# A change to a kernel

A Trainium2 kernel in raw Bass. Each change is traced through the code before it is run; then its result is given, and at the end why.

## The inputs

From the reference program:

~~~python
D_MODEL = 1024
BATCH = 1
SEQ = 512
DEPTH = 1
D_MIX = D_MODEL
D_S5 = D_MIX // 2
S5_GROUP = 16
N_S5_GROUPS = D_S5 // S5_GROUP
S5_STATE = 64
D_GDN = D_MIX - D_S5
GDN_HEAD_DIM = 128
N_GDN_HEADS = D_GDN // GDN_HEAD_DIM
CONV_WIDTH = 4
CHUNK = 64
D_IN = D_S5 + 4 * D_GDN + 2 * N_GDN_HEADS
N_EXPERT_GROUPS = 4
EXPERTS_PER_GROUP = 8
N_EXPERTS = N_EXPERT_GROUPS * EXPERTS_PER_GROUP
TOP_K_IN_GROUP = 2
D_EXPERT = D_MODEL // 4
N_MOD = 6
EPS = 1e-6
DEPTH_2 = 2
N_META = 16
BLOCK = 128
PAD = BLOCK - N_META
D_RNN = D_MODEL
LRU_BLOCKS = 8
LRU_BS = D_RNN // LRU_BLOCKS
LRU_C = 8.0
CONV_A = 4
N_Q_HEADS = 16
N_KV_HEADS = 2
HEAD_DIM = 64
Q_PER_KV = N_Q_HEADS // N_KV_HEADS
WINDOW = 128
Q_DIM = N_Q_HEADS * HEAD_DIM
KV_DIM = N_KV_HEADS * HEAD_DIM
EVEN_IN = 2 * D_RNN + Q_DIM + 2 * KV_DIM
EVEN_MIX = D_RNN + Q_DIM
D_SSM = 2 * D_MODEL
SSD_HEADDIM = 64
SSD_HEADS = D_SSM // SSD_HEADDIM
SSD_GROUPS = 8
SSD_HPG = SSD_HEADS // SSD_GROUPS
SSD_STATE = 128
CONV_C = 4
def setup_inputs(seed=0):
    out = dict(first_inputs(seed))
    for name, value in second_inputs(seed + 1).items():
        if name != "x":
            out[name + "_2"] = value
    return out
def setup_inputs(seed=0):
    import zlib
    import numpy as np
    out = dict(_drawn_inputs(seed))
    spreads = {}
    factors = {'norm1_g': 3.403,
     'lam_re': 64.0,
     'log_step': 101.464,
     's5_b_re': 158.568,
     's5_b_im': 150.832,
     's5_c_re': 167.456,
     's5_c_im': 157.536,
     'w_glu': 2.837,
     'b_glu': 64.0,
     'gdn_norm_g': 3.889,
     'l0_lru_b_a_2': 33.578,
     'l0_lru_b_x_2': 8.0,
     'l0_ffn_conv_b_2': 5.375,
     'l1_ssm_conv_b_2': 7.726,
     'l1_ffn_conv_b_2': 8.0,
     'norm2_g': 6.214,
     'lam_im': 35.304}
    for name, (base, spread) in spreads.items():
        noise = np.random.default_rng([zlib.crc32(name.encode()), seed]).standard_normal(out[name].shape)
        drawn = base * np.exp(spread * noise) if base else spread * noise
        out[name] = jnp.asarray(drawn.astype(out[name].dtype))
    for name, factor in factors.items():
        out[name] = (out[name] * factor).astype(out[name].dtype)
    return out
~~~

## The kernel

This version passes the check below. Parts that the changes do not touch are left out, as marked.

~~~python
from contextlib import ExitStack
import numpy as np
import concourse.bass as bass
from concourse import mybir
F32 = mybir.dt.float32
I32 = mybir.dt.int32
U32 = mybir.dt.uint32
ALU = mybir.AluOpType
ACT = mybir.ActivationFunctionType
AX = mybir.AxisListType.X
P = 128
WORK = 30720
# ... lines 13 to 15 left out
META = 16
T2 = SEQ + META
HALF = T2 // 2
# ... lines 19 to 22 left out
CHUNKS = SEQ // P
LEVELS = 7
EXPERTS = 32
GROUPS = 4
# ... lines 27 to 29 left out
MSTEPS = [0, 0, 0, 0] + 6 * [1, 0, 0] + [1, 1]
MSLOTS = 6
MPAIR, MWHICH, MSLOT, MBEFORE, MLOADS = [], [], [], [], []
# ... lines 33 to 50 left out
HEAD = 64
Q_TILES = Q_HEADS * HEAD // P
FF = 2816 // P
SSD_X = 16
SSD_G = 8
SSD_H = 32
CH2 = [(0, META)] + [(META + P * i, P) for i in range(4)]
WSLOTS = 4
UNIT = 16 * P
# ... lines 60 to 87 left out
PARAMS = [("c", 8), ("b_ada", 48), ("norm1_g", 8), ("norm2_g", 8), ("normf_g", 8), ("s5_d", 4), ("b_glu", 4),
# ... lines 89 to 92 left out
          ("pre2", 8), ("post2", 8), ("ssm_w", 128), ("ssm_b", 32), ("gate_norm", 16), ("d_skip", 16),
          ("dt_bias2", 32), ("a_log2", 32), ("fpre2", 8), ("fpost2", 8), ("fw2", 132), ("fb2", 44)]
PCOL, _n = {}, 0
for _name, _w in PARAMS:
    PCOL[_name] = _n
# ... lines 98 to 104 stand in the diff
    CCOL[_name] = _n
    _n += _w
NCON = _n
FAR = 1e30
def shape_constants():
    out = np.zeros((P, NCON), np.float32)
    def put(name, a):
        out[:, CCOL[name]:CCOL[name] + a.shape[-1]] = a
# ... lines 113 to 123 left out
    put("dist0", np.concatenate([far(i >= m, i - m)], 1))
    own = far(i >= j, i - j)
    put("dist1", np.concatenate([np.minimum(META + i - m, P).astype(np.float32), own], 1))
    dist = i + P - band
    put("dist2", np.concatenate([np.full((P, META), float(P), np.float32), far((dist >= 0) & (dist < P), dist)], 1))
# ... lines 129 to 134 stand in the diff
    put("out_at", (2 * token + np.arange(2 * CHUNKS)[None, :] // CHUNKS - NOWHERE).astype(np.float32))
    put("eps", np.full((P, 1), EPS, np.float32))
    return out
def program(nc, a):
    with ExitStack() as ctx:
# ... lines 140 to 142 left out
        def sem(name):
            if name not in sems:
                sems[name] = ctx.enter_context(nc.semaphore(name))
            return sems[name]
# ... lines 147 to 151 left out
        sq = sb("sq", 2, T2)
        rs = sb("rs", T2)
# ... lines 154 to 157 left out
        ps = ctx.enter_context(nc.psum_tensor("ps", [P, 8, 512], F32))
        def at(off, *shape):
            n = int(np.prod(shape))
            v = work[:, off:off + n]
            if len(shape) == 1:
                return v
            names = " ".join(f"d{i}" for i in range(len(shape)))
            return v.rearrange(f"p ({names}) -> p {names}", **{f"d{i}": s for i, s in enumerate(shape)})
        def pcol(name, i=0, n=1):
            return par[:, PCOL[name] + i:PCOL[name] + i + n]
        def ccol(name, i=0, n=1):
            return con[:, CCOL[name] + i:CCOL[name] + i + n]
        ident, ones, upto, eps = ccol("ident", 0, P), ccol("ones", 0, P), ccol("upto", 0, P), ccol("eps")
        def pair(q, half=0, n=512):
# ... lines 172 to 174 left out
        def halves(x):
            return x.rearrange("p (s n) -> p s n", s=2)
# ... lines 177 to 219 left out
        mw = [at(3 * UNIT * n, 3 * UNIT) for n in (1, 2, 3, 0)]
# ... lines 221 to 235 left out
        r32 = [at(R0 + 144 + 128 * n, CHUNKS, EXPERTS) for n in range(6)]
# ... lines 237 to 266 left out
        z2 = at(0, SSD_X, T2)
        xbc = at(8448, SSD_X + 2 * SSD_G, T2)
        st2 = at(25344, SSD_H, HEAD)
# ... lines 270 to 276 stand in the diff
        eg2 = [at_u(1024 + 512 * n, 512).rearrange("p (h n) -> p h n", h=4) for n in range(2)]
# ... lines 278 to 285 stand in the diff
            def load_unit(n, slot, waits=True):
                if waits:
                    name, count = ENDED[n - WSLOTS]
                    sp.wait_ge(sem(name), count)
                sp.dma_start(ring[:, slot, :], a["stream"][n]).then_inc(sem(f"unit_loaded{slot}"), 16)
# ... lines 291 to 294 left out
            def stream_rest(stage):
                n0, units = U0[stage] + WSLOTS, dict((s[0], s[1]) for s in STAGES)[stage] - WSLOTS
                trips = max(units, 0) // WSLOTS
                if trips > 1 and stage != "in1":
                    per = ENDED[n0][1] - ENDED[n0 - WSLOTS][1]
                    with sp.Fori(0, trips) as i:
                        for j in range(WSLOTS):
                            slot = (n0 + j) % WSLOTS
                            sp.wait_ge(sem("tile_done"), i * per + ENDED[n0 + j - WSLOTS][1])
                            sp.dma_start(ring[:, slot, :], a["stream"][i * WSLOTS + (n0 + j)]
                                         ).then_inc(sem(f"unit_loaded{slot}"), 16)
# ... lines 306 to 309 left out
            sp.dma_start(par[:, :], a["params"]).then_inc(sem("inputs_loaded"), 16)
            sp.dma_start(con[:, :], a["consts"]).then_inc(sem("inputs_loaded"), 16)
            sp.dma_start(h[:, :, META:T2], a["x_fm"]).then_inc(sem("inputs_loaded"), 16)
            stream_first("mod1")
            sp.dma_start(s5w, a["s5"]).then_inc(sem("weights_loaded"), 16)
            sp.dma_start(wgate, a["w_gates"].rearrange("p (k n) -> p k n", k=DT)).then_inc(sem("weights_loaded"), 16)
            sp.dma_start(wrouter[:, :, :], a["w_router"].rearrange("p (k n) -> p k n", k=DT)).then_inc(sem("weights_loaded"), 16)
            sp.dma_start(h[:, :, 0:META], a["meta_fm"]).then_inc(sem("weights_loaded"), 16)
            stream_rest("mod1")
            for stage in ("in1", "glu"):
                stream_first(stage)
# ... lines 321 to 335 stand in the diff
            sp.wait_ge(sem("tile_done"), Q0["out1"] + DT)
            load_expert(3)
            load_expert(4)
# ... lines 339 to 347 stand in the diff
            for p in range(2):
                sp.wait_ge(sem(f"rows_stored{p}"), 16 * (len(MSTEPS) // 2))
            for c in range(CHUNKS):
                sp.dma_start(yk[:, c, :, :], rows_out[2 * P * c:2 * P * (c + 1), :].rearrange("(p t) n -> p t n", t=2)
                             ).then_inc(sem(f"result_loaded{c // 2}"), 16)
            load_unit(U0["in0"], U0["in0"] % WSLOTS)
            sp.wait_ge(sem("moe_added"), DT)
            sp.dma_start(w_lru, a["w_lru"].rearrange("p (m k n) -> p m k n", m=2, k=LRU)).then_inc(sem("lru_loaded"), 16)
            sp.dma_start(wdt[:, :, :], a["w_dt"].rearrange("p (k n) -> p k n", k=DT)).then_inc(sem("lru_loaded"), 16)
# ... lines 357 to 360 left out
            for half, (lo, hi) in enumerate(((META, HALF), (HALF, T2))):
                for k in range(DT):
                    sp.wait_ge(sem("h_updated"), (6 + half) * DT + k + 1)
                    sp.dma_start(a["out"][:, k, lo - META:hi - META], h[:, k, lo:hi]).then_inc(sem("out_stored"), 16)
            sp.wait_ge(sem("out_stored"), 32 * DT)
# ... lines 366 to 368 left out
        def _(pe):
# ... lines 370 to 395 left out
            pe.wait_ge(sem("cz_ready"), 1)
# ... lines 397 to 429 left out
            def s5_in(j):
# ... lines 431 to 434 left out
                lo = 32 * (j % 4)
# ... lines 436 to 439 left out
            def s5_out(j):
# ... lines 441 to 443 left out
                lo = 32 * (j % 4)
# ... lines 445 to 464 left out
            unit_wait(U0["glu"])
            pe.wait_ge(sem("y5_gelu"), NS5)
# ... lines 467 to 473 stand in the diff
            pe.wait_ge(sem("silu_qkv"), 12)
            pe.wait_ge(sem("csum_read"), 1)
            for c in range(CHUNKS):
# ... lines 477 to 479 left out
                bank = 4 + 2 * (c % 2)
# ... lines 481 to 487 left out
                for hd in range(HEADS):
                    m = pe.matmul(ps[:, 2, hd * P:(hd + 1) * P], gate[:, 4 * c + hd:4 * c + hd + 1].broadcast_to([P, P]),
                                  upto, start=True, stop=True)
# ... lines 491 to 579 left out
            m.then_inc(sem("router_done"), 1)
            for c in range(CHUNKS):
                for s in range(2):
                    if c >= 1:
                        pe.wait_ge(sem("xtok_read"), 2 * c + s - 1)
# ... lines 585 to 591 stand in the diff
                              start=(j == 0), stop=(j == c))
# ... lines 593 to 599 stand in the diff
            m.then_inc(sem("places_done"), 1)
            def rows_turned(s):
                p = s % 2
# ... lines 603 to 608 left out
            def gate_up(s):
                p = s % 2
                pe.wait_ge(sem("xt_read"), s + 1)
                for n in (2 * s, 2 * s + 1):
                    if MSTEPS[s]:
                        pe.wait_ge(sem(f"over_loaded{n % 2}"), 16 * (MSTEPS[:s].count(1) + 1))
                    else:
                        pe.wait_ge(sem(f"gu_loaded{MSLOT[n]}"), 16 * MLOADS[n])
# ... lines 617 to 689 left out
                if t == 2 * LRU:
                    lru_gates(LRU - 1)
            pe.wait_ge(sem("tile_read"), q0 + 27 + 2)
# ... lines 693 to 699 stand in the diff
                lo, cnt = CH2[c]
                if n >= 2:
                    pe.wait_ge(sem("scores_read"), n - 1)
                for e in range(2):
                    rows = slice(64 * e, 64 * e + 64)
# ... lines 705 to 715 left out
            def turn(n):
# ... lines 717 to 719 left out
                if n == 0:
                    pe.wait_ge(sem("v_read"), 1)
# ... lines 722 to 876 left out
            pe.wait_ge(sem("ssm_silu"), 2 * SSD_X)
            SSD = [(c, g) for c in range(len(CH2)) for g in range(SSD_G)]
            def ssd_in(n):
                c, g = SSD[n]
# ... lines 881 to 891 stand in the diff
                for e in range(2):
                    m = pe.transpose(ps[0:cnt, b + 1, (2 + e) * P:(3 + e) * P], xbc[:, 2 * g + e, tok], ident)
                m.then_inc(sem("ssd_in_done"), 1)
            def ssd_out(n):
                c, g = SSD[n]
                lo, cnt = CH2[c]
                pe.wait_ge(sem("ssd_dve"), n + 1)
                pe.wait_ge(sem("ssd_pool"), n + 1)
                if n >= 2:
# ... lines 901 to 932 stand in the diff
        def _(act):
            def norm_squares(n, src, ready, count0, ncols):
                for k in range(DT):
# ... lines 936 to 939 left out
                    act.activation(sq[:, k % 2, 0:ncols], src(k), ACT.Square).then_inc(sem("squares_ready"), 1)
# ... lines 941 to 952 left out
            act.activation(cz[:, :, 31], pcol("c", 0, DT), ACT.Silu).then_inc(sem("cz_ready"), 1)
            norm_squares(0, lambda k: h[:, k, META:T2], lambda k: ("inputs_loaded", INPUTS), 0, SEQ)
            norm_root(0, SEQ)
            act.activation(s5s[:, 0, :], pcol("log_step", 0, 16), ACT.Exp).then_inc(sem("s5_trig"), 1)
            act.wait_ge(sem("s5_angle"), 1)
# ... lines 958 to 961 left out
            act.activation(modrow, ps[:, 3, 0:P], ACT.Copy).then_inc(sem("mod_copied"), 1)
# ... lines 963 to 970 left out
            for t in range(NS5):
                act.wait_ge(sem("tile_done"), q0 + t + 1)
                act.activation(us5[:, t, :], pair(q0 + t), ACT.Copy).then_inc(sem("tile_read"), 1)
            for j in range(16):
                q = q0 + NS5 + j
                act.wait_ge(sem("tile_done"), q + 1)
                if j < 12:
# ... lines 978 to 981 left out
                    act.activation(cbuf[j % 2][:, 3:], pair(q), ACT.Copy).then_inc(sem("tile_read"), 1)
                else:
                    act.activation(z1[:, j - 12, :], pair(q), ACT.Silu).then_inc(sem("tile_read"), 1)
# ... lines 985 to 987 left out
                if j >= 8:
                    act.wait_ge(sem("silu_qkv"), j - 7)
                    act.wait_ge(sem("squares_used"), j - 1)
                    act.activation(sq[:, j % 2, 0:SEQ], qkv[:, j - 8, :], ACT.Square).then_inc(sem("squares_ready"), 1)
# ... lines 992 to 995 left out
            act.activation(modrow, ps[:, 3, 0:P], ACT.Copy).then_inc(sem("mod_copied"), 1)
# ... lines 997 to 1000 left out
            act.activation(sp2, sp2, ACT.Exp).then_inc(sem("softplus_exp"), 1)
            act.wait_ge(sem("softplus_one"), 1)
            act.activation(sp3, sp3, ACT.Ln)
# ... lines 1004 to 1010 stand in the diff
                    act.wait_ge(sem("mix1_ready"), t)
                act.activation(sig, pair(Q0["glu"] + t), ACT.Sigmoid, bias=pcol("b_glu", t)
                               ).then_inc(sem("tile_read"), 1)
            act.wait_ge(sem("tail_arg"), 1)
            act.activation(ecs, csum, ACT.Exp)
            act.activation(egt, gtot, ACT.Exp)
            act.activation(etail, etail, ACT.Exp).then_inc(sem("gate_exps"), 1)
            for c in range(CHUNKS):
                act.wait_ge(sem("diff_ready"), c + 1)
                act.activation(dtmp, dtmp, ACT.Exp).then_inc(sem("decay_ready"), 1)
# ... lines 1021 to 1091 left out
            def tile_copy(q, out, func=ACT.Copy, scale=1.0):
                act.wait_ge(sem("tile_done"), q + 1)
                act.activation(halves(out), pair2(q), func, scale=scale).then_inc(sem("tile_read"), 1)
            def lru_functions(i):
# ... lines 1096 to 1107 left out
                act.activation(t_lru[:, b, :], t_lru[:, b, :], ACT.Sqrt).then_inc(sem("lru_root"), 1)
# ... lines 1109 to 1119 left out
            for t in range(Q_TILES):
                tile_copy(q0 + 2 * LRU + t, q_fm[:, t, :], scale=HEAD ** -0.5)
                if t == 0:
                    lru_functions(LRU - 1)
# ... lines 1124 to 1130 stand in the diff
            ATT = [(c, hp) for c in range(len(CH2)) for hp in range(Q_TILES)]
            for n in range(len(ATT) + 2):
                if n < len(ATT):
                    c, hp = ATT[n]
                    cnt, nk, b = CH2[c][1], (META, META + P, META + 2 * P, META + 2 * P, META + 2 * P)[c], n % 3
# ... lines 1136 to 1152 left out
                if n >= 2:
                    c, hp = ATT[n - 2]
                    lo, cnt = CH2[c]
# ... lines 1156 to 1229 left out
            for t in range(4):
                act.wait_ge(sem("tile_done"), q0 + t + 1)
                src = pair2(q0 + t) if t != 2 else ps[:, 4:6, 0:HALF]
                act.activation(halves(z2[:, t, :]), src, ACT.Silu).then_inc(sem("tile_read"), 1)
# ... lines 1234 to 1240 left out
            def ssm_tile(t, par):
# ... lines 1242 to 1244 left out
                act.activation(halves(pad[par][:, 3:]), pair2(q0 + par), ACT.Copy).then_inc(sem("tile_read"), 1)
# ... lines 1246 to 1259 left out
            act.activation(sb2, sb2, ACT.Exp).then_inc(sem("softplus_exp"), 1)
            act.wait_ge(sem("softplus_one"), 3)
            act.activation(sc2, sc2, ACT.Ln)
            act.activation(egt2[:, 0, :], pcol("a_log2", 0, SSD_H), ACT.Exp).then_inc(sem("softplus_ln"), 1)
            act.wait_ge(sem("tail_arg"), 2)
# ... lines 1265 to 1291 stand in the diff
        ROUND = 12582912.0
        PI_A = 6.28125
        PI_B = float(np.float32(np.floor((2 * np.pi - PI_A) * 2 ** 21) / 2 ** 21))
        PI_C = float(np.float32(2 * np.pi - PI_A - PI_B))
        @block.vector
        def _(dve):
            def ts(out, x, s1, s2, op0, op1=None):
                return dve.tensor_scalar(out, x, s1, s2, op0, op1) if op1 is not None else dve.tensor_scalar(out, x, s1, None, op0)
            def tt(out, x, y, op):
                return dve.tensor_tensor(out, x, y, op)
            def stt(out, x, s, y, op0, op1):
                return dve.scalar_tensor_tensor(out=out, in0=x, scalar=s, in1=y, op0=op0, op1=op1)
            mul, add, sub, lo_, hi_ = ALU.mult, ALU.add, ALU.subtract, ALU.min, ALU.max
            def norm_apply(n, gain, src, dst, ncols, shift=None):
# ... lines 1306 to 1309 left out
                if shift is None:
                    for k in range(DT):
                        stt(dst(k), src(k), gain(k), rs[:, 0:ncols], mul, mul).then_inc(sem("normed"), 1)
                else:
                    stt(dst(0), src(0), gain(0), rs[:, 0:ncols], mul, mul)
                    for k in range(DT):
# ... lines 1316 to 1318 left out
                        ts(dst(k), dst(k), shift(k), None, add).then_inc(sem("normed"), 1)
# ... lines 1320 to 1360 left out
            ts(S(4), S(4), -1.0, float(np.float32(np.pi / 2)), mul, add).then_inc(sem("s5_angle"), 1)
# ... lines 1362 to 1413 left out
            for tab, size in ((fine, 32), (coarse, 16)):
# ... lines 1415 to 1417 left out
                while n < size:
# ... lines 1419 to 1429 left out
                    tt(tab[0][:, :, n:2 * n], t[0], t[1], sub)
                    tt(tab[1][:, :, n:2 * n], t[2], t[3], add)
                    tt(S(15), S(17), S(18), sub)
# ... lines 1433 to 1439 stand in the diff
                dve.drain()
                stt(qkv[:, i, :], qkv[:, i, :], float(P) ** -0.5 if i < HEADS else 1.0, rs[:, 0:SEQ], mul, mul
                    ).then_inc(sem("qk_ready"), 1)
            q0 = Q0["in1"]
            for j in range(S5_TILES):
# ... lines 1445 to 1450 left out
                C, Sn = table[j % 2]
# ... lines 1452 to 1468 left out
                tt(p5[3], z5[1], C, mul).then_inc(sem("table_used"), 1)
# ... lines 1470 to 1483 left out
            stt(y5[:, 3, :], us5[:, 3, :], pcol("s5_d", 3), ps[:, 7, 0:SEQ], mul, add).then_inc(sem("y5_ready"), 1)
# ... lines 1485 to 1497 left out
            tt(sp2, sp2, sp1, lo_).then_inc(sem("softplus_arg"), 1)
# ... lines 1499 to 1510 left out
            stt(ch(gate), ch(gate), -1.0, per_head(sp4[:, 0:HEADS]), mul, mul).then_inc(sem("gate_ready"), 1)
            for t in range(NS5):
# ... lines 1513 to 1519 stand in the diff
            tt(etail, gtot, csum, sub).then_inc(sem("tail_arg"), 1)
            dve.wait_ge(sem("gate_exps"), 1)
# ... lines 1522 to 1524 left out
            for c in range(CHUNKS):
# ... lines 1526 to 1532 left out
                ts(dtmp, dtmp, 0.0, None, lo_).then_inc(sem("diff_ready"), 1)
                dve.wait_ge(sem("turned"), c + 1)
                bank = 4 + 2 * (c % 2)
                tt(kb_g[:, c], heads(bank), per_tok(bcs), mul)
                tt(k_tail[:, c], heads(bank), per_tok(etail), mul)
                tt(v_b[:, c], heads(bank + 1), per_tok(beta), mul).then_inc(sem("turned_read"), 1)
# ... lines 1539 to 1595 left out
            dve.wait_ge(sem("router_done"), 1)
# ... lines 1597 to 1613 left out
            tt(r4[1], lg, over(r1[0], GROUPS), sub).then_inc(sem("choice_arg"), 1)
# ... lines 1615 to 1623 left out
            first_max(r32[0], EXPERTS, "exp_rank", r1[2], r32[1], r32[4], r1[1])
            dve.drain()
            stt(r32[2], r32[1], -2.0 * FAR, r32[0], mul, add)
            dve.drain()
# ... lines 1628 to 1634 stand in the diff
            ts(r1[5], r1[6], 1.0, None, add)
            dve.drain()
            tt(r1[4], r1[4], r1[5], mul)
# ... lines 1638 to 1694 left out
            dve.drain().then_inc(sem("slots_ready"), 1)
# ... lines 1696 to 1835 left out
            def conv_dyn(out, buf, taps, cols, n_cols, bias, i):
                n = taps - 1
                col = lambda c: par[:, bass.ds(i + c, 1)]
# ... lines 1839 to 1860 left out
            with dve.Fori(0, SSD_X) as i:
                for j in range(2):
                    dve.wait_ge(sem("tile_read"), i * 2 + (q0 + j + 3))
                    conv_dyn(xbc[:, bass.ds(i * 2 + j, 1), :].rearrange("p o n -> p (o n)"), pad[j], CONV_C,
                             PCOL["ssm_w"] + j, 2 * SSD_X, PCOL["ssm_b"] + j, i * 2).then_inc(sem("ssm_conv"), 1)
# ... lines 1866 to 1878 left out
            tt(sa2, sa2, tail2, mul).then_inc(sem("softplus_one"), 1)
# ... lines 1880 to 1884 left out
            stt(da2, dt2, -1.0, chunks(egt2[:, 0, :]), mul, mul).then_inc(sem("gate_ready"), 1)
# ... lines 1886 to 1891 left out
            ts(tail2, tail2, 0.0, None, lo_).then_inc(sem("tail_arg"), 1)
            SSD = [(c, g) for c in range(nc5) for g in range(SSD_G)]
            def ssd_mask(n):
                c, g = SSD[n]
# ... lines 1896 to 1902 stand in the diff
                dve.wait_ge(sem("ssd_out_done"), n + 1)
                st = st2[:, 4 * g:4 * g + 4, :]
# ... lines 1905 to 1911 stand in the diff
                        m = stt(st[:, e, :], st[:, e, :], egt2[:, c, head:head + 1], new[:, e, :], mul, add)
                else:
                    m = dve.tensor_copy(st, new)
                m.then_inc(sem("st2_ready"), 1)
                dve.drain().then_inc(sem("ssd_out_read"), 1)
            dve.wait_ge(sem("gate_exps"), 2)
            for n in range(len(SSD) + 2):
                if n < len(SSD):
                    c, g = SSD[n]
                    (lo, cnt), b = CH2[c], n % 2
                    dve.wait_ge(sem("ssd_in_done"), n + 1)
# ... lines 1923 to 1957 stand in the diff
                C, Sn = (x.rearrange("p (a b) -> p a b", b=32) for x in table[j % 2])
                t1, t2 = (x.rearrange("p (a b) -> p a b", b=32) for x in tabt)
                f = [x[:, j, :].unsqueeze(1).broadcast_to([P, 16, 32]) for x in fine]
                g = [x[:, j, :].unsqueeze(2).broadcast_to([P, 16, 32]) for x in coarse]
# ... lines 1962 to 1971 left out
            for v in range(LEVELS):
                mask = ccol("levels", v * P, P).unsqueeze(1).broadcast_to([P, HEADS, P])
                for c in range(CHUNKS):
# ... lines 1975 to 1980 left out
                    pool.tensor_tensor(a_lev[:, c], amat[:, c], mask, ALU.mult).then_inc(sem("level_ready"), 1)
# ... lines 1982 to 2003 left out
            for s in range(len(MSTEPS)):
# ... lines 2005 to 2007 left out
                if s + 2 < len(MSTEPS) and MSTEPS[s + 2]:
                    pool.wait_ge(sem("dn_done"), MBEFORE[2 * s + 4] + 1)
                    if MSTEPS[s + 1]:
                        pool.wait_ge(sem("over_loaded0"), 16 * MSTEPS[:s + 2].count(1))
                        pool.wait_ge(sem("over_loaded1"), 16 * MSTEPS[:s + 2].count(1))
# ... lines 2013 to 2016 left out
            for n in range(len(CH2) * Q_TILES):
                c, hp = n // Q_TILES, n % Q_TILES
                cnt = CH2[c][1]
                if n == 0:
                    pool.wait_ge(sem("lru_out"), LRU)
                if n >= 3:
# ... lines 2023 to 2040 stand in the diff
def _blocks(w, order=None):
    k, m = w.shape[0] // P, w.shape[1] // P
    b = w.reshape(k, P, m, P).transpose(2, 0, 1, 3)
# ... lines 2044 to 2073 left out
    return np.concatenate([_columns(t) for t in w], 1)
def _params(a):
    pairs = np.array([t for i in range(FF) for t in (i, FF + i)])
    rows = lambda v: np.broadcast_to(np.asarray(v).reshape(1, -1), (P, np.asarray(v).size))
# ... lines 2078 to 2097 left out
    return np.concatenate([values[name] for name, _ in PARAMS], 1)
# ... lines 2099 to 2141 left out
~~~

## The check

Each version is built for the chip and then run in the instruction-level simulator with its race detector on. The run must end, and the outputs must be finite and agree with the reference within bounds. A version can fail by a data race, a semaphore race, a deadlock, NaN or inf, wrong values, a read of memory that it has not written, or a refusal by the build. The simulator fills memory that was never written with NaN and refuses most reads of bytes that still belong to an earlier tile.

## Change 1, to the kernel above

~~~diff
--- before.py
+++ after.py
@@ -98,7 +98,7 @@
     _n += _w
 NPAR = _n
 CONSTS = [("ident", P), ("ones", P), ("upto", P), ("levels", LEVELS * P), ("dist1", META + P), ("dist2", META + 2 * P),
-          ("dist0", META), ("strict", P), ("grp_rank", GROUPS), ("exp_rank", EXPERTS), ("col", P), ("tok_at", 2 * CHUNKS),
+          ("dist0", META), ("strict", P), ("grp_rank", GROUPS), ("exp_rank", EXPERTS), ("col", P), ("pick", 2 * SSD_G - 1), ("tok_at", 2 * CHUNKS),
           ("out_at", 2 * CHUNKS), ("row", 1), ("eps", 1), ("ln", 1)]
 CCOL, _n = {}, 0
 for _name, _w in CONSTS:
@@ -129,6 +129,7 @@
     put("grp_rank", np.broadcast_to(GROUPS - np.arange(GROUPS, dtype=np.float32), (P, GROUPS)))
     put("exp_rank", np.broadcast_to(EXPERTS - np.arange(EXPERTS, dtype=np.float32), (P, EXPERTS)))
     put("row", i.astype(np.float32))
+    put("pick", np.broadcast_to((np.arange(2 * SSD_G - 1) == SSD_G - 1).astype(np.float32), (P, 2 * SSD_G - 1)))
     put("col", np.broadcast_to(np.arange(P, dtype=np.float32), (P, P)))
     token = i + P * (np.arange(2 * CHUNKS) % CHUNKS)[None, :]
     put("tok_at", (token - NOWHERE).astype(np.float32))
@@ -270,7 +271,6 @@
         T0 = 27392
         xdd = at(T0, 2, 4, HEAD)
         b_tok = at(T0 + 512, 2, P)
-        cbm = at(T0 + 768, 2, P)
         dt2, da2, cs2, gt2_, tail2, egt2, sa2, sb2, sc2 = [at(T0 + 1024 + 160 * n, len(CH2), SSD_H) for n in range(9)]
         at_u = lambda off, n: uf[:, off:off + n]
         decay2 = [at_u(512 * n, 512).rearrange("p (h n) -> p h n", h=4) for n in range(2)]
@@ -278,8 +278,9 @@
         cdec = [at_u(2048 + 512 * n, 512).rearrange("p (h n) -> p h n", h=4) for n in range(2)]
         xdt = [at_u(3072 + 256 * n, 256).rearrange("p (h n) -> p h n", h=4) for n in range(2)]
         m2_out = at(16896, DT, T2)
-        gsq = [sq[:, e, :] for e in range(2)]
-        groot = [at_u(T2 * n, T2) for n in range(2)]
+        gsq = [sq[:, n, 0:2 * P].rearrange("p (e n) -> p e n", e=2) for n in range(2)]
+        gsum = [(5, 0), (6, 0), (6, P), (7, 0), (7, P)]
+        groot = rs[0:SSD_G, :]
         block = ctx.enter_context(nc.Block())
         @block.sync
         def _(sp):
@@ -321,15 +322,21 @@
                 stream_rest(stage)
             stream_first("out1")
             assert U0["in0"] % WSLOTS == 3
-            def load_expert(n):
+            def load_gate_up(n):
                 slot, before = MSLOT[n], MBEFORE[n]
-                rows = a["experts"][MWHICH[n] * P:(MWHICH[n] + 1) * P, :]
                 if before is not None:
                     sp.wait_ge(sem("gu_done"), before + 1)
-                sp.dma_start(mw[slot][:, 0:2 * UNIT], rows[:, 0:2 * UNIT]).then_inc(sem(f"gu_loaded{slot}"), 16)
+                sp.dma_start(mw[slot][:, 0:2 * UNIT], a["experts"][MWHICH[n] * P:(MWHICH[n] + 1) * P, 0:2 * UNIT]
+                             ).then_inc(sem(f"gu_loaded{slot}"), 16)
+            def load_down(n):
+                slot, before = MSLOT[n], MBEFORE[n]
                 if before is not None:
                     sp.wait_ge(sem("dn_done"), before + 1)
-                sp.dma_start(mw[slot][:, 2 * UNIT:], rows[:, 2 * UNIT:]).then_inc(sem(f"dn_loaded{slot}"), 16)
+                sp.dma_start(mw[slot][:, 2 * UNIT:], a["experts"][MWHICH[n] * P:(MWHICH[n] + 1) * P, 2 * UNIT:]
+                             ).then_inc(sem(f"dn_loaded{slot}"), 16)
+            def load_expert(n):
+                load_gate_up(n)
+                load_down(n)
             sp.wait_ge(sem("mix1_ready"), 8)
             for n in range(3):
                 load_expert(n)
@@ -339,9 +346,12 @@
             sp.wait_ge(sem("xtok_stored"), 16 * CHUNKS)
             sp.wait_ge(sem("moves_ready"), 2)
             load_expert(5)
-            for n in range(6, 2 * len(MSTEPS)):
-                if not MSTEPS[n // 2]:
-                    load_expert(n)
+            for s in range(3, len(MSTEPS)):
+                if not MSTEPS[s]:
+                    load_gate_up(2 * s)
+                    load_gate_up(2 * s + 1)
+                    load_down(2 * s)
+                    load_down(2 * s + 1)
             sp.wait_ge(sem("dn_done"), len(MSTEPS) - 1)
             for n in range(U0["in0"] + 1, U0["in0"] + WSLOTS):
                 load_unit(n, n % WSLOTS)
@@ -467,7 +477,7 @@
             for t in range(NS5):
                 out_tile(Q0["glu"] + t, U0["glu"], 4 * t, [y5[:, k, :] for k in range(NS5)], SEQ, Q0["glu"] + t + 1)
             pe.wait_ge(sem("gate_ready"), 1)
-            pe.wait_ge(sem("beta_ready"), 1)
+            pe.wait_ge(sem("cz_ready"), 2)
             pe.matmul(ps[:, 3, 448:464], upto, gate, start=True, stop=True)
             pe.matmul(ps[:, 3, 480:496], ones, gate, start=True, stop=True).then_inc(sem("csum_done"), 1)
             pe.wait_ge(sem("qk_ready"), 8)
@@ -585,7 +595,7 @@
                     for k in range(4):
                         m = pe.transpose(ps[:, 2 + s, k * P:(k + 1) * P], u[:, 4 * s + k, c * P:(c + 1) * P], ident)
                     m.then_inc(sem("xtok_done"), 1)
-            pe.wait_ge(sem("chosen_ready"), 1)
+            pe.wait_ge(sem("slots_ready"), 1)
             for c in range(CHUNKS):
                 for j in range(c + 1):
                     pe.matmul(ps[:, 1, 32 * c:32 * c + 32], ones if j < c else ccol("strict", 0, P), r32[5][:, j, :],
@@ -593,7 +603,7 @@
             for j in range(CHUNKS):
                 m = pe.matmul(ps[:, 1, 128:160], ones, r32[5][:, j, :], start=(j == 0), stop=(j == CHUNKS - 1))
             m.then_inc(sem("places_done"), 1)
-            pe.wait_ge(sem("slots_ready"), 1)
+            pe.wait_ge(sem("slots_ready"), 2)
             for n in range(2 * CHUNKS):
                 m = pe.matmul(ps[:, 7, 0:2 * len(MSTEPS)], slot_row[:, n, :],
                               slot_is[:, n].rearrange("p t s -> p (t s)"), start=(n == 0), stop=(n == 2 * CHUNKS - 1))
@@ -693,7 +703,7 @@
             pe.wait_ge(sem("lru_sig"), LRU)
             for c, (lo, n) in enumerate(CH2):
                 m = pe.transpose(ps[0:n, 4 + c // 4, c % 4 * P:(c % 4 + 1) * P], v_fm[:, lo:lo + n], ident)
-            m.then_inc(sem("v_turned"), 1)
+            m.then_inc(sem("router_done"), 1)
             ATT = [(c, hp) for c in range(len(CH2)) for hp in range(Q_TILES)]
             def scores(n):
                 c, hp = ATT[n]
@@ -881,11 +891,12 @@
                 lo, cnt = CH2[c]
                 tok = slice(lo, lo + cnt)
                 if n >= 2:
-                    pe.wait_ge(sem("ssd_diff"), n - 1)
+                    pe.wait_ge(sem("ssd_decay"), n - 1)
+                    pe.wait_ge(sem("ssd_dve"), n - 1)
                 b = 2 * (n % 2)
                 for e in range(4):
-                    pe.matmul(ps[:, b, P * e:P * e + cnt], da2[0:cnt, c, 4 * g + e:4 * g + e + 1].broadcast_to([cnt, P]),
-                              upto[0:cnt, 0:cnt], start=True, stop=True)
+                    pe.transpose(ps[:, b, P * e:P * e + cnt], cs2[0:cnt, c, 4 * g + e:4 * g + e + 1].broadcast_to([cnt, P]),
+                                 ident[0:cnt, 0:cnt])
                 B, C = xbc[:, SSD_X + g, tok], xbc[:, SSD_X + SSD_G + g, tok]
                 pe.matmul(ps[0:cnt, b + 1, 0:cnt], B, C, start=True, stop=True)
                 pe.transpose(ps[0:cnt, b + 1, P:2 * P], B, ident)
@@ -901,32 +912,42 @@
                     pe.wait_ge(sem("ssd_out_read"), n - 1)
                 if c:
                     pe.wait_ge(sem("st2_ready"), n - SSD_G + 1)
-                for e in range(4):
-                    out = ps[64 * (e % 2):64 * (e % 2) + 64, 4 + n % 2, P * (e // 2):P * (e // 2) + cnt]
-                    pe.matmul(out, xdt[n % 2][0:cnt, e, :], decay2[n % 2][0:cnt, e, 0:cnt], start=True, stop=(c == 0),
-                              tile_position=(0, 64 * (e % 2)))
-                    if c:
-                        pe.matmul(out, st2[:, 4 * g + e, :], cdec[n % 2][:, e, 0:cnt], start=False, stop=True,
-                                  tile_position=(0, 64 * (e % 2)))
+                for part in range(2 if c else 1):
+                    for e in range(4):
+                        out = ps[64 * (e % 2):64 * (e % 2) + 64, 4 + n % 2, P * (e // 2):P * (e // 2) + cnt]
+                        if part == 0:
+                            pe.matmul(out, xdt[n % 2][0:cnt, e, :], decay2[n % 2][0:cnt, e, 0:cnt], start=True, stop=(c == 0),
+                                      tile_position=(0, 64 * (e % 2)))
+                        else:
+                            pe.matmul(out, st2[:, 4 * g + e, :], cdec[n % 2][:, e, 0:cnt], start=False, stop=True,
+                                      tile_position=(0, 64 * (e % 2)))
                 pe.matmul(ps[:, 6 + n % 2, 0:256], b_tok[0:cnt, n % 2, :], xdd[0:cnt, n % 2].rearrange("p h n -> p (h n)"),
                           start=True, stop=True).then_inc(sem("ssd_out_done"), 1)
+            def group_sums(n):
+                c, g = SSD[n]
+                cnt, (bank, col) = CH2[c][1], gsum[c]
+                pe.wait_ge(sem("group_squares"), n + 1)
+                for e in range(2):
+                    m = pe.matmul(ps[0:SSD_G, bank, 256 + col:256 + col + cnt], ccol("pick", SSD_G - 1 - g, SSD_G),
+                                  gsq[n % 2][:, e, 0:cnt], start=(g == 0 and e == 0), stop=(g == SSD_G - 1 and e == 1))
+                m.then_inc(sem("group_sums"), 1)
             ssd_in(0)
-            for n in range(len(SSD) + 1):
+            for n in range(len(SSD) + 4):
                 if n + 1 < len(SSD):
                     ssd_in(n + 1)
-                if n:
+                if 1 <= n <= len(SSD):
                     ssd_out(n - 1)
+                if n >= 4:
+                    group_sums(n - 4)
+            pe.wait_ge(sem("group_inverse"), 1)
+            pe.wait_ge(sem("ssd_out_read"), len(SSD))
             for g in range(SSD_G):
-                pe.wait_ge(sem("group_squares"), 2 * g + 2)
                 if g >= 2:
-                    pe.wait_ge(sem("group_root"), g - 1)
-                if g < 2:
-                    pe.wait_ge(sem("ssd_diff"), len(SSD))
-                for e in range(2):
-                    for s in range(2):
-                        m = pe.matmul(ps[:, 2 * (g % 2) + s, 0:HALF], ones, gsq[e][:, s * HALF:(s + 1) * HALF],
-                                      start=(e == 0), stop=(e == 1))
-                m.then_inc(sem("group_sums"), 1)
+                    pe.wait_ge(sem("mix2_ready"), 2 * (g - 1))
+                for s in range(2):
+                    m = pe.matmul(ps[:, 4 + 2 * (g % 2) + s, 0:HALF], ident[0:SSD_G, g:g + 1].broadcast_to([SSD_G, P]),
+                                  groot[:, s * HALF:(s + 1) * HALF], start=True, stop=True)
+                m.then_inc(sem("group_spread"), 1)
             out_product("out2", [xbc[:, k, :] for k in range(SSD_X)], ("mix2_ready", SSD_X), 8)
             ffn("up2", "down2", 10, 8 * DT)
         @block.scalar
@@ -1004,7 +1025,7 @@
             act.activation(sp4[:, 0:HEADS], pcol("a_log", 0, HEADS), ACT.Exp).then_inc(sem("softplus_ln"), 1)
             act.activation(beta.rearrange("p (c h) -> p c h", c=CHUNKS),
                            ps[:, 3, 384:416].rearrange("p (c h) -> p c h", c=CHUNKS)[:, :, HEADS:8], ACT.Sigmoid
-                           ).then_inc(sem("beta_ready"), 1)
+                           ).then_inc(sem("cz_ready"), 1)
             for t in range(NS5):
                 act.wait_ge(sem("tile_done"), Q0["glu"] + t + 1)
                 if t:
@@ -1124,7 +1145,7 @@
             for t in range(2):
                 tile_copy(q0 + 24 + t, k_fm[:, t, :])
             tile_copy(q0 + 26, v_fm)
-            act.wait_ge(sem("v_turned"), 1)
+            act.wait_ge(sem("router_done"), 2)
             act.activation(v_tok[0:META, 0, :], ps[0:META, 4, 0:P], ACT.Copy)
             act.activation(v_tok[:, 1:4, :], ps[:, 4, P:].rearrange("p (c n) -> p c n", c=3), ACT.Copy)
             act.activation(v_tok[:, 4, :], ps[:, 5, 0:P], ACT.Copy).then_inc(sem("v_read"), 1)
@@ -1265,27 +1286,38 @@
             act.activation(tail2, tail2, ACT.Exp)
             act.activation(egt2, gt2_, ACT.Exp).then_inc(sem("gate_exps"), 1)
             SSD = [(c, g) for c in range(len(CH2)) for g in range(SSD_G)]
-            for n, (c, g) in enumerate(SSD):
-                cnt = CH2[c][1]
-                bank = ps[:, 2 * (n % 2), :].rearrange("p (h n) -> p h n", h=4)
-                act.wait_ge(sem("ssd_in_done"), n + 1)
+            def group_square(n):
+                (lo, cnt), g = CH2[SSD[n][0]], SSD[n][1]
+                act.wait_ge(sem("gated"), n + 1)
                 if n >= 2:
-                    act.wait_ge(sem("ssd_pool"), n - 1)
-                act.activation(eg2[n % 2][:, :, 0:cnt], bank[:, :, 0:cnt], ACT.Exp).then_inc(sem("ssd_eg"), 1)
-                act.wait_ge(sem("ssd_diff"), n + 1)
-                d = decay2[n % 2][0:cnt, :, 0:cnt]
-                act.activation(d, d, ACT.Exp).then_inc(sem("ssd_decay"), 1)
-            for g in range(SSD_G):
-                for e in range(2):
-                    act.wait_ge(sem("gated"), 2 * g + e + 1)
-                    if g:
-                        act.wait_ge(sem("group_sums"), g)
-                    act.activation(gsq[e], xbc[:, 2 * g + e, :], ACT.Square).then_inc(sem("group_squares"), 1)
-                act.wait_ge(sem("group_sums"), g + 1)
-                if g >= 2:
-                    act.wait_ge(sem("mix2_ready"), 2 * (g - 1))
-                act.activation(halves(groot[g % 2]), ps[:, 2 * (g % 2):2 * (g % 2) + 2, 0:HALF], ACT.Sqrt, bias=eps,
-                               scale=1.0 / (2 * P)).then_inc(sem("group_root"), 1)
+                    act.wait_ge(sem("group_sums"), n - 1)
+                act.activation(gsq[n % 2][:, :, 0:cnt], xbc[:, 2 * g:2 * g + 2, lo:lo + cnt], ACT.Square
+                               ).then_inc(sem("group_squares"), 1)
+            for n in range(len(SSD) + 3):
+                if n < len(SSD):
+                    c, g = SSD[n]
+                    cnt, b = CH2[c][1], n % 2
+                    act.wait_ge(sem("ssd_in_done"), n + 1)
+                    if n >= 2:
+                        act.wait_ge(sem("ssd_out_done"), n - 1)
+                    bank = ps[:, 2 * b, :].rearrange("p (h n) -> p h n", h=4)
+                    d = decay2[b][0:cnt, :, 0:cnt]
+                    for e in range(4):
+                        act.activation(d[:, e, :], bank[0:cnt, e, 0:cnt], ACT.Relu, scale=-1.0,
+                                       bias=cs2[0:cnt, c, 4 * g + e:4 * g + e + 1])
+                    if c:
+                        act.activation(eg2[b][:, :, 0:cnt], bank[:, :, 0:cnt], ACT.Exp).then_inc(sem("ssd_eg"), 1)
+                    act.activation(b_tok[0:cnt, b, :], ps[0:cnt, 2 * b + 1, P:2 * P], ACT.Copy)
+                    act.drain()
+                    act.activation(d, d, ACT.Exp, scale=-1.0).then_inc(sem("ssd_decay"), 1)
+                if n >= 3:
+                    group_square(n - 3)
+            act.wait_ge(sem("group_sums"), len(SSD))
+            for c, (lo, cnt) in enumerate(CH2):
+                bank, col = gsum[c]
+                m = act.activation(groot[:, lo:lo + cnt], ps[0:SSD_G, bank, 256 + col:256 + col + cnt], ACT.Sqrt,
+                                   bias=eps[0:SSD_G, :], scale=1.0 / (2 * P))
+            m.then_inc(sem("v_read"), 1)
             product_out("out2", m2_out, 8)
             ffn("up2", "down2", 10, 1)
         INV_2PI = float(np.float32(1 / (2 * np.pi)))
@@ -1433,7 +1465,7 @@
                     ts(S(16), S(19), 2.0, None, mul)
                     n *= 2
                 dve.drain()
-            dve.drain().then_inc(sem("powers_ready"), 1)
+            dve.drain().then_inc(sem("s5_angle"), 1)
             def head_normed(i):
                 dve.wait_ge(sem("l2_read"), i + 1)
                 dve.reciprocal(rs[:, 0:SEQ], rs[:, 0:SEQ])
@@ -1513,7 +1545,7 @@
                 dve.wait_ge(sem("tile_read"), Q0["glu"] + t + 3)
                 tt(mix[:, t, :], y5[:, t, :], sig, mul).then_inc(sem("mix1_ready"), 1)
             dve.wait_ge(sem("csum_done"), 1)
-            dve.wait_ge(sem("beta_ready"), 1)
+            dve.wait_ge(sem("cz_ready"), 2)
             dve.tensor_copy(csum, ps[:, 3, 448:464])
             dve.tensor_copy(gtot, ps[:, 3, 480:496]).then_inc(sem("csum_read"), 1)
             dve.drain()
@@ -1628,7 +1660,7 @@
             first_max(r32[2], EXPERTS, "exp_rank", r1[3], r32[3], r32[4], r1[1])
             tt(r1[6], r1[3], r1[2], sub).then_inc(sem("choice_arg"), 1)
             dve.drain()
-            tt(r32[5], r32[1], r32[3], add).then_inc(sem("chosen_ready"), 1)
+            tt(r32[5], r32[1], r32[3], add).then_inc(sem("slots_ready"), 1)
             dve.wait_ge(sem("choice_exp"), 1)
             dve.tensor_reduce(r1[4], r4[1], AX, add)
             dve.wait_ge(sem("choice_exp"), 2)
@@ -1896,7 +1928,7 @@
                 cnt, b = CH2[c][1], n % 2
                 dve.wait_ge(sem("ssd_decay"), n + 1)
                 d = decay2[b][0:cnt, :, 0:cnt]
-                tt(d, d, cbm[0:cnt, b, 0:cnt].unsqueeze(1).broadcast_to([cnt, 4, cnt]), mul).then_inc(sem("ssd_dve"), 1)
+                tt(d, d, ps[0:cnt, 2 * b + 1, 0:cnt].unsqueeze(1).broadcast_to([cnt, 4, cnt]), mul).then_inc(sem("ssd_dve"), 1)
             def ssd_result(n):
                 c, g = SSD[n]
                 (lo, cnt), b = CH2[c], n % 2
@@ -1905,7 +1937,8 @@
                 new = ps[:, 6 + b, 0:256].rearrange("p (h n) -> p h n", h=4)
                 for e in range(2):
                     x = xbc[:, 2 * g + e, lo:lo + cnt]
-                    stt(x, x, pcol("d_skip", 2 * g + e), ps[:, 4 + b, P * e:P * e + cnt], mul, add)
+                    m = stt(x, x, pcol("d_skip", 2 * g + e), ps[:, 4 + b, P * e:P * e + cnt], mul, add)
+                m.then_inc(sem("ssd_y"), 1)
                 if c:
                     for e in range(4):
                         head = 4 * g + e
@@ -1923,35 +1956,29 @@
                     if n >= 2:
                         dve.wait_ge(sem("ssd_out_done"), n - 1)
                     bank = ps[:, 2 * b + 1, :]
-                    tt(cbm[0:cnt, b, 0:cnt], bank[0:cnt, 0:cnt], upto[0:cnt, 0:cnt], mul)
-                    dve.tensor_copy(b_tok[0:cnt, b, :], bank[0:cnt, P:2 * P])
+                    tt(bank[0:cnt, 0:cnt], bank[0:cnt, 0:cnt], upto[0:cnt, 0:cnt], mul)
                     tt(xdt[b][0:cnt], bank[0:cnt, 2 * P:].rearrange("p (h n) -> p h n", h=4),
                        dt2[0:cnt, c, 4 * g:4 * g + 4].unsqueeze(2).broadcast_to([cnt, 4, HEAD]), mul
                        ).then_inc(sem("ssd_xdt"), 1)
-                    dve.wait_ge(sem("ssd_eg"), n + 1)
-                    d = decay2[b][0:cnt, :, 0:cnt]
-                    for e in range(4):
-                        m = ts(d[:, e, :], ps[0:cnt, 2 * b, P * e:P * e + cnt], cs2[0:cnt, c, 4 * g + e:4 * g + e + 1],
-                               0.0, sub, lo_)
-                    m.then_inc(sem("ssd_diff"), 1)
+                if n == 1:
+                    dve.drain()
                 if 1 <= n <= len(SSD):
                     ssd_mask(n - 1)
                 if n >= 2:
                     ssd_result(n - 2)
-            for t in range(SSD_X):
-                tt(xbc[:, t, :], xbc[:, t, :], z2[:, t, :], mul).then_inc(sem("gated"), 1)
+            dve.wait_ge(sem("v_read"), 2)
+            dve.reciprocal(groot, groot).then_inc(sem("group_inverse"), 1)
             for g in range(SSD_G):
-                dve.wait_ge(sem("group_root"), g + 1)
-                dve.reciprocal(groot[g % 2], groot[g % 2])
-                dve.drain()
+                dve.wait_ge(sem("group_spread"), g + 1)
                 for e in range(2):
-                    x = xbc[:, 2 * g + e, :]
-                    stt(x, x, pcol("gate_norm", 2 * g + e), groot[g % 2], mul, mul).then_inc(sem("mix2_ready"), 1)
+                    x = halves(xbc[:, 2 * g + e, :])
+                    stt(x, x, pcol("gate_norm", 2 * g + e), ps[:, 4 + 2 * (g % 2):6 + 2 * (g % 2), 0:HALF], mul, mul
+                        ).then_inc(sem("mix2_ready"), 1)
             edge(8, m2_out, lambda k: pcol("post2", k), lambda k: pcol("fpre2", k))
             ffn("up2", 10, 2, 1, None)
         @block.gpsimd
         def _(pool):
-            pool.wait_ge(sem("powers_ready"), 1)
+            pool.wait_ge(sem("s5_angle"), 2)
             for j in range(S5_TILES):
                 if j >= 2:
                     pool.wait_ge(sem("table_used"), j - 1)
@@ -2023,18 +2050,26 @@
                     pool.wait_ge(sem("prob_turned"), n - 2)
                 pool.tensor_tensor(prob[0:cnt, n % 3, :, 0], ccol("strict", 0, 1)[0:cnt, :].broadcast_to([cnt, 2]),
                                    pcol("sinks", 2 * hp, 2)[0:cnt, :], ALU.subtract).then_inc(sem("sinks_placed"), 1)
-            for n in range(len(CH2) * SSD_G):
-                c, g = n // SSD_G, n % SSD_G
-                (lo, cnt), b = CH2[c], n % 2
+            for n in range(len(CH2) * SSD_G + 2):
+                if n < len(CH2) * SSD_G:
+                    c, g = n // SSD_G, n % SSD_G
+                    (lo, cnt), b = CH2[c], n % 2
+                    if n >= 2:
+                        pool.wait_ge(sem("ssd_out_done"), n - 1)
+                    pool.wait_ge(sem("ssd_xdt"), n + 1)
+                    m = pool.tensor_tensor(xdd[0:cnt, b], xdt[b][0:cnt], tail2[0:cnt, c, 4 * g:4 * g + 4].unsqueeze(2).broadcast_to(
+                        [cnt, 4, HEAD]), ALU.mult)
+                    if c:
+                        pool.wait_ge(sem("ssd_eg"), n - SSD_G + 1)
+                        C = xbc[:, SSD_X + SSD_G + g, lo:lo + cnt]
+                        m = pool.tensor_tensor(cdec[b][:, :, 0:cnt], eg2[b][:, :, 0:cnt], C.unsqueeze(1).broadcast_to([P, 4, cnt]),
+                                               ALU.mult)
+                    m.then_inc(sem("ssd_pool"), 1)
                 if n >= 2:
-                    pool.wait_ge(sem("ssd_out_done"), n - 1)
-                pool.wait_ge(sem("ssd_xdt"), n + 1)
-                pool.tensor_tensor(xdd[0:cnt, b], xdt[b][0:cnt], tail2[0:cnt, c, 4 * g:4 * g + 4].unsqueeze(2).broadcast_to(
-                    [cnt, 4, HEAD]), ALU.mult)
-                pool.wait_ge(sem("ssd_eg"), n + 1)
-                C = xbc[:, SSD_X + SSD_G + g, lo:lo + cnt]
-                pool.tensor_tensor(cdec[b][:, :, 0:cnt], eg2[b][:, :, 0:cnt], C.unsqueeze(1).broadcast_to([P, 4, cnt]),
-                                   ALU.mult).then_inc(sem("ssd_pool"), 1)
+                    (lo, cnt), g = CH2[(n - 2) // SSD_G], (n - 2) % SSD_G
+                    pool.wait_ge(sem("ssd_y"), n - 1)
+                    x = xbc[:, 2 * g:2 * g + 2, lo:lo + cnt]
+                    pool.tensor_tensor(x, x, z2[:, 2 * g:2 * g + 2, lo:lo + cnt], ALU.mult).then_inc(sem("gated"), 1)
 def _units(blocks):
     n = len(blocks) // 16
     return blocks.reshape(n, 16, P, P).transpose(0, 2, 1, 3).reshape(n, P, UNIT)
~~~

### Trace

1. Hunks in order.
- CONSTS/put: new `pick`, 15 columns, one at column 7.
- `cbm` removed; `gsq` becomes `sq[:, n, 0:256]` as [2,128]; `gsum` table; `groot = rs[0:8]`.
- SP: expert loads split and reordered.
- Renames: `beta_ready`→`cz_ready` 2, `chosen_ready`→`slots_ready` 1 (old one 2), `v_turned`→`router_done` 2, `powers_ready`→`s5_angle` 2, `group_root`→`v_read` 2.
- PE `ssd_in`: waits `ssd_decay`, `ssd_dve`; transpose of broadcast `cs2` replaces the matmul into bank b.
- PE `ssd_out`: loop split into `part` 0 and 1, banks 4/5.
- PE `group_sums`: banks 5, 6, 7, columns 256 up; spread matmuls into banks 4 to 7.
- ACT: Relu, Exp, `b_tok` copy, `group_square`, Sqrt.
- DVE: masks bank 2b+1 in place, new `ssd_y`, reciprocal of `groot`.
- Pool: `ssd_eg` only for c>0, gating moved here.

2. Renames. `cz_ready`: both increments on ACT, Silu first, Sigmoid later. Can PE's wait for 1 be met by the second? The Sigmoid follows ACT waits on `tile_done`, which PE raises after that wait. Closed. `slots_ready`: second increment is `dve.drain()` after work on `places_done`, which PE raises after its wait for 1 presumably consumed in lines left out. `router_done` 2 and `v_read` 2 come from phases far later on the same engine. `s5_angle`: ACT waits for 1; the second increment lies after lines 1362 to 1413, left out. No printed line shows ambiguity.

3. SP reorder. `load_gate_up(2s+1)` now precedes `load_down(2s)`. Each keeps its own `gu_done`/`dn_done` wait and per-slot semaphore. `MBEFORE` is left out; a cycle cannot be traced.

4. `ssd_out`, accumulation. Output for head e: partitions `64*(e%2)` to +64, bank `4+n%2`, columns `P*(e//2)`. So e=0 and e=2 share partitions 0-63 (quadrants 0, 1) at columns 0 and 128; e=1 and e=3 share partitions 64-127. Chunk c=0 (n=0..7): one part, four single matmuls, correct. For n=8 (c=1, g=0, cnt=128, bank 4):
- part 0, e=0 `start=True`: clears bank 4, quadrants 0-1, sets columns 0..127.
- e=1: same on quadrants 2-3.
- e=2 `start=True`: clears the bits of the whole bank on quadrants 0-1, sets columns 128..255. The bits of e=0 are gone.
- e=3: clears those of e=1.
- part 1, e=0 `start=False`: bits clear, so `st2·cdec` overwrites the intra-chunk term.
- e=1 likewise; e=2 and e=3 add properly.
The Trainium skill, page "PSUM — Partial Sum Buffer", states that a `first_mm` clears the written bits over the whole 2 KiB bank on the quadrants written, so a second open group there makes the first group's next matmul overwrite, with no error. The old order closed e=0 before e=2 opened. By that page, half the heads lose their intra-chunk term for n=8..39: wrong values on every schedule.

5. `group_sums` groups. `start=(g == 0 and e == 0)`, group held open over eight trips in bank 5, 6 or 7, quadrant 0. For c=0, bank 5, columns 256..271: `group_sums(0)` at iteration 4, `group_sums(1)` at iteration 5. Iteration 6 issues `ssd_out(5)` into bank 5 with `start=True` on quadrants 0-1, and iteration 4 issued `ssd_out(3)` before. So after iteration 6 `group_sums(2)` e=0 finds clear bits and overwrites all eight partitions, zeroing rows 0 and 1. Banks 6/7 suffer likewise from `ps[:, 6 + n % 2, 0:256]`, `start=True`. Zeroed sums give `sqrt(eps)`, finite but wrong scale. By that page, a second wrong-value fault.

6. Does `group_sums` collide with DVE reads? PE iteration 4: `ssd_in(5)`, `ssd_out(3)`, `group_sums(0)`. `ssd_out(3)` writes banks 5 and 7 and raises `ssd_out_done` to 4. DVE `ssd_result(3)` waits `ssd_out_done >= 4` and reads `ps[:, 5, P*e:P*e+16]` on all partitions. PE next waits only `group_squares >= 1` and writes `ps[0:8, 5, 256:272]`. `group_squares` 1 follows `gated` 1, `ssd_y` 1, that is `ssd_result(0)`. Nothing ties it to `ssd_result(3)`, and `ssd_result(3)` does not wait on `group_sums`. PE write and DVE read of bank 5, quadrant 0, are unordered; bytes are disjoint (columns 0..143 against 256..271). The same page states that a different address in the same bank and quadrant still collides, and the check counts a bank conflict as a race. It is met at c=0, before step 4's n=8.

7. ACT and DVE on bank 2b+1. Trip n=0: both wait `ssd_in_done >= 1`. DVE runs `tt(bank[0:cnt, 0:cnt], bank..., upto, mul)`, reading and writing bank 1, columns 0..15, then reads columns 256 up for `xdt`. ACT runs `activation(b_tok..., ps[0:cnt, 2*b+1, P:2*P], Copy)`, bank 1, partitions 0..15. ACT has no wait on `ssd_xdt`; DVE waits on `ssd_decay` only in `ssd_mask`, one trip later. The removed `dve.wait_ge(sem("ssd_eg"), n + 1)` was what kept DVE off bank 2b until ACT had left it, and the old code had no ACT access of bank 2b+1. Now a DVE write and an ACT read share bank 1, quadrant 0, unordered, on the very first trip. The skill lists ScalarE against VectorE pairs as colliding, disjoint columns included. This is the earliest conflict.

8. Reuse by `ssd_in(n)`. n=2 writes banks 0, 1 after `ssd_decay >= 1` (ACT drained its Relu, Exp and copy before that increment) and `ssd_dve >= 1` (mask read bank 1). Closed. `ssd_mask(0)` reads what DVE wrote in trip 0: `dve.drain()` at n==1 precedes it.

9. `eg2[b]`. The wait `act.wait_ge(sem("ssd_pool"), n - 1)` became `ssd_out_done >= n-1`; `ssd_out(n-2)` waited `ssd_pool >= n-1`, so Pool's read is covered. `ssd_eg` counts: n=8 gives 1, Pool waits 8-8+1=1; n=39 gives 32. `b_tok` reaches PE through `ssd_dve` after `ssd_decay`.

10. Operands. DVE ops take one PSUM tensor input except the in-place mask, also one. Pool touches SBUF only. Transpose input [cnt,128] broadcast, output [128,cnt], fp32; the Trainium skill does not say whether a broadcast operand is refused there. `cs2` is written by DVE in lines left out; PE's wait for it is not printed, so a further race cannot be traced. `gsum` maximum column 256+128+128=512 fits. `pick` slice `7-g..15-g` has its one at index g.

11. Deadlock. ACT iteration 3 needs `gated` 1, needing `ssd_result(0)`, needing `ssd_out(0)`: all earlier. PE `group_sums(0)` needs ACT iteration 3, which needs `ssd_in(3)` and `ssd_out(1)`, issued at iteration 2. ACT iteration 5 needs `group_sums >= 1` (PE iteration 4). Last: counts reach 40. No cycle.

12. Weighing. By the page named in step 4, steps 4 and 5 give wrong values. Steps 7 and 6 give unordered same-bank accesses by two engines, missing any semaphore on every schedule, and reached earlier, at n=0 and n=3. Both are byte-disjoint, so if the detector compares bytes alone it would report neither. The forecast is a PSUM bank conflict reported as a data race first, wrong values next.

Verdict before the run: it fails with a data race (chance of passing: 4 in 100).

### Result

The version failed with a data race.

~~~text
PsumBankConflict: PSUM bank conflict (core 0): Activation READ(ps) and the earlier DVE READ(ps) both use PSUM bank 1, partitions 0-31, and nothing orders them: the earlier instruction is DVE instruction #1531 and engine Activation is only synchronized with DVE instructions through #1529.
Prior Instruction I-13091 : DVE TensorTensor out=[dt.float32@u_set+3072:[[4224, 16], [1, 256]]] in=[dt.float32@ps_set+768:[[4096, 16], [1, 256]], dt.float32@work_set+28416:[[30720, 16], [1, 4], [0, 64]]] op=AluOpType.mult  update:S[ssd_xdt]++1
Current Instruction I-9838 : ACT Activation out=[dt.float32@work_set+27904:[[30720, 16], [1, 128]]] in=[dt.float32@ps_set+640:[[4096, 16], [1, 128]], 0, 1, 0] func=ActivationFunctionType.Copy 
~~~

## Trying a fix

Step 7 found it: DVE #1531, I-13091, reads bank 1 for `ssd_xdt`; Activation I-9838 copies `b_tok` from it, synchronized only through #1529. ACT needs `ssd_xdt`. Steps 4, 5 and 6 hold too: heads that share partitions must close in turn, and group sums need banks 6 and 7 alone.

~~~diff
--- before.py
+++ after.py
@@ -280,5 +280,5 @@
         m2_out = at(16896, DT, T2)
         gsq = [sq[:, n, 0:2 * P].rearrange("p (e n) -> p e n", e=2) for n in range(2)]
-        gsum = [(5, 0), (6, 0), (6, P), (7, 0), (7, P)]
+        gsum = [(6, -P), (6, 0), (6, P), (7, 0), (7, P)]
         groot = rs[0:SSD_G, :]
         block = ctx.enter_context(nc.Block())
@@ -913,14 +913,12 @@
                 if c:
                     pe.wait_ge(sem("st2_ready"), n - SSD_G + 1)
-                for part in range(2 if c else 1):
-                    for e in range(4):
-                        out = ps[64 * (e % 2):64 * (e % 2) + 64, 4 + n % 2, P * (e // 2):P * (e // 2) + cnt]
-                        if part == 0:
-                            pe.matmul(out, xdt[n % 2][0:cnt, e, :], decay2[n % 2][0:cnt, e, 0:cnt], start=True, stop=(c == 0),
-                                      tile_position=(0, 64 * (e % 2)))
-                        else:
-                            pe.matmul(out, st2[:, 4 * g + e, :], cdec[n % 2][:, e, 0:cnt], start=False, stop=True,
-                                      tile_position=(0, 64 * (e % 2)))
-                pe.matmul(ps[:, 6 + n % 2, 0:256], b_tok[0:cnt, n % 2, :], xdd[0:cnt, n % 2].rearrange("p h n -> p (h n)"),
+                for e in range(4):
+                    out = ps[64 * (e % 2):64 * (e % 2) + 64, 4 + n % 2, P * (e // 2):P * (e // 2) + cnt]
+                    pe.matmul(out, xdt[n % 2][0:cnt, e, :], decay2[n % 2][0:cnt, e, 0:cnt], start=True, stop=(c == 0),
+                              tile_position=(0, 64 * (e % 2)))
+                    if c:
+                        pe.matmul(out, st2[:, 4 * g + e, :], cdec[n % 2][:, e, 0:cnt], start=False, stop=True,
+                                  tile_position=(0, 64 * (e % 2)))
+                pe.matmul(ps[:, 4 + n % 2, 256:512], b_tok[0:cnt, n % 2, :], xdd[0:cnt, n % 2].rearrange("p h n -> p (h n)"),
                           start=True, stop=True).then_inc(sem("ssd_out_done"), 1)
             def group_sums(n):
@@ -1308,4 +1306,5 @@
                     if c:
                         act.activation(eg2[b][:, :, 0:cnt], bank[:, :, 0:cnt], ACT.Exp).then_inc(sem("ssd_eg"), 1)
+                    act.wait_ge(sem("ssd_xdt"), n + 1)
                     act.activation(b_tok[0:cnt, b, :], ps[0:cnt, 2 * b + 1, P:2 * P], ACT.Copy)
                     act.drain()
@@ -1935,5 +1934,5 @@
                 dve.wait_ge(sem("ssd_out_done"), n + 1)
                 st = st2[:, 4 * g:4 * g + 4, :]
-                new = ps[:, 6 + b, 0:256].rearrange("p (h n) -> p h n", h=4)
+                new = ps[:, 4 + b, 256:512].rearrange("p (h n) -> p h n", h=4)
                 for e in range(2):
                     x = xbc[:, 2 * g + e, lo:lo + cnt]
~~~

The wait orders both DVE accesses before the copy, and DVE reaches that increment without this trip's ACT work. Results and states fill the 512 columns of banks 4 and 5, guarded by `ssd_out_read`. Banks 6 and 7 hold one open sum at a time, so no start clears it. The remaining risk is left-out code: the ordering of `cs2` before PE's first transpose, or what `out_product` waits for. Chance of passing: 77 in 100.

The patched version passed the check.

The run confirms that the build and the detector accept the five edits together. The patched version was not run on a chip. The `ssd_xdt` wait cures the reported fault and gives up the overlap of the `b_tok` copy with DVE's reads. The edits for steps 4 to 6 were not tested alone. The head order takes back the `part` split of the change. That `cs2` and `out_product` are ordered rests on left-out lines.

## Why change 1 failed

Two engines on one PSUM bank and quadrant need ordering, even for two reads of disjoint columns; the message and the Trainium skill, page "PSUM — Partial Sum Buffer", agree. Before the change DVE alone read bank 2b+1 in this loop, `b_tok` copy included, so its own queue kept these accesses apart.

On a chip, overlapping reads raise `PSUM_COLLISION` and can return wrong data (not run).

The trace in hindsight. Step 7 decided it, with the right bank, quadrant, engines and missing wait. It closed on the DVE mask write against the ACT copy; the message names the `xdt` read, which the step also listed. The mask is likely unordered too, since ACT is synchronized only through #1529 and the `xdt` read is #1531.

The result settles the doubt of step 12: for two engines' accesses to PSUM the detector works by bank and quadrant, not by bytes. Steps 4 to 6 were never reached by a run of their own; the patched version removes what they describe. Steps 2 (`slots_ready`, `s5_angle`), 3 (`MBEFORE`) and 10 (`cs2`, the broadcast transpose) left points open; the patched version leaves those lines as they were and passed, so none of them fails this check.

To carry over. When a PSUM read is moved from one engine to another, list every access by another engine to that bank and quadrant, in the same trip or a neighbouring one, and find what orders each pair; disjoint columns and read against read do not exempt the pair.
